# A change to a kernel

A Trainium2 kernel in Tile. Each change is traced through the code before it is run; then its result is given, and at the end why.

## The inputs

From the reference program:

~~~python
D_MODEL = 1024
BATCH = 1
SEQ = 256
DEPTH = 2
N_MIXERS = 2
N_HEADS = 8
HEAD_DIM = D_MODEL // N_HEADS
DIFF_HALF = HEAD_DIM // 2
MOBA_BLOCK = 256
MOBA_TOPK = 3
Q_BLOCK = 128
D_FF = -(-8 * D_MODEL // (3 * 256)) * 256
N_BUCKETS = 32
MAX_EXACT = N_BUCKETS // 2
MAX_DISTANCE = 2048
N_MOBA_LAYERS = (DEPTH + 1) // 2
N_DIFF_LAYERS = DEPTH // 2
RMS_EPS = 1e-6
NEG_INF = -1e30
DEPTH_2 = 1
N_MIXERS_2 = 3
CONF_CONV_WIDTH = 31
POOL_WINDOWS = (2, 4, 8, 16)
POOL_GROUPS = len(POOL_WINDOWS)
POOL_GROUP_DIM = D_MODEL // POOL_GROUPS
SHORT_CONV_WIDTH = 3
FFN_CONV_WIDTH = 3
D_FF_2 = 2816
LN_EPS = 1e-5
N_A = (DEPTH_2 + N_MIXERS_2 - 1) // N_MIXERS_2
N_B = (DEPTH_2 + N_MIXERS_2 - 2) // N_MIXERS_2
N_C = (DEPTH_2 + N_MIXERS_2 - 3) // N_MIXERS_2
_drawn_inputs = setup_inputs
def setup_inputs(seed=0):
    out = dict(first_inputs(seed))
    for name, value in second_inputs(seed + 1).items():
        if name != "x":
            out[name + "_2"] = value
    return out
def setup_inputs(seed=0):
    import zlib
    import numpy as np
    out = dict(_drawn_inputs(seed))
    spreads = {}
    factors = {'mod_b_2': 2.814,
     'norm_pre_mix_2': 5.671,
     'norm_post_mix_2': 6.04,
     'norm_pre_ffn_2': 4.676,
     'norm_post_ffn_2': 6.213,
     'a_pw1_b_2': 8.0,
     'a_dw_b_2': 7.641,
     'a_ln_g_2': 5.156,
     'a_ln_b_2': 8.0,
     'a_pw2_b_2': 8.0,
     'f_dw_b_2': 8.0}
    for name, (base, spread) in spreads.items():
        noise = np.random.default_rng([zlib.crc32(name.encode()), seed]).standard_normal(out[name].shape)
        drawn = base * np.exp(spread * noise) if base else spread * noise
        out[name] = __import__('jax').numpy.asarray(drawn.astype(out[name].dtype))
    for name, factor in factors.items():
        out[name] = (out[name] * factor).astype(out[name].dtype)
    return out
~~~

## The kernel

This version passes the check below.

~~~python
import math
from contextlib import ExitStack
import numpy as np
import concourse.bass as bass
import concourse.tile as tile
from concourse import mybir
from concourse.masks import make_identity
from concourse._compat import with_exitstack
F32 = mybir.dt.float32
F32R = mybir.dt.float32r
AF = mybir.ActivationFunctionType
ALU = mybir.AluOpType
PSUM = bass.MemoryType.PSUM
DRAM = bass.MemoryType.DRAM
P = 128
S = 256
D = 1024
NH = 8
DH = 128
FF = 2816
NK = D // P
EPS = 1e-6
LN_EPS = 1e-5
CW = 31
N_BUCKETS = 32
MAX_DISTANCE = 2048
BIG = 1e30
DVE_TILES = 2
PE_TILES = tuple(range(DVE_TILES, D // P))
UW = S + CW
def bucket_rows():
    exact = N_BUCKETS // 2
    rel = np.maximum(255 - np.arange(384), 0)
    nf = np.maximum(rel, 1).astype(np.float32)
    large = exact + (np.log(nf / np.float32(exact)) / np.float32(math.log(MAX_DISTANCE / exact))
                     * np.float32(N_BUCKETS - exact)).astype(np.int32)
    large = np.minimum(large, N_BUCKETS - 1)
    b = np.where(rel < exact, rel, large)
    return (b[None, :] == np.arange(N_BUCKETS)[:, None]).astype(np.float32)
@with_exitstack
def net(ctx: ExitStack, tc: tile.TileContext, a, out):
    nc = tc.nc
    def pool(name, bufs, **kw):
        return ctx.enter_context(tc.tile_pool(name=name, bufs=bufs, **kw))
    one = pool("one", 1)
    rawp = pool("rawp", 4)
    hlp = pool("hlp", 8)
    coef = pool("coef", 3)
    two = pool("two", 2)
    work = pool("work", 10)
    small = pool("small", 4)
    big = pool("big", 1)
    acc = pool("acc", 4, space=PSUM)
    up = pool("up", 2, space=PSUM)
    tr = pool("tr", 2, space=PSUM)
    dram = pool("dram", 1, space=DRAM)
    spare = ["v", "oh", "ol"]
    def load(parts):
        if spare:
            raw = big.tile([P, 2048], F32, name="raw0", tag=spare.pop())
        else:
            raw = rawp.tile([P, 2048], F32, name="raw")
        for dst, src in parts(raw):
            nc.sync.dma_start(dst, src)
        return raw
    def parked(*tags):
        rooms = []
        for tag in tags:
            if tag == "q":
                for _ in range(2):
                    t = two.tile([P, 1024], F32R, name="park", tag=tag)
                    rooms.append(t)
            else:
                t = big.tile([P, 2, 1024], F32R, name="park", tag=tag)
                rooms += [t[:, 0, :], t[:, 1, :]]
        return rooms
    def split(raw, blocks=False, rooms=None):
        pieces = []
        for j in range(2):
            r = raw[:, 1024 * j:1024 * j + 1024]
            if rooms:
                h, l = rooms[2 * j], rooms[2 * j + 1]
            else:
                h = hlp.tile([P, 1024], F32R, name="h")
                l = hlp.tile([P, 1024], F32R, name="l")
            if blocks:
                r = raw.rearrange("p (k n) -> p k n", k=8)[:, :, j * P:j * P + P]
                h, l = (t.rearrange("p (k n) -> p k n", k=8) for t in (h, l))
            nc.scalar.activation(h, r, AF.Copy)
            for k in (slice(0, 4), slice(4, 8)) if blocks else (slice(0, 512), slice(512, 1024)):
                nc.vector.tensor_sub(l[:, k], r[:, k], h[:, k].bitcast(F32))
            pieces.append((h, l))
        return pieces
    def rows_unit(w, k0, c0, rooms=None):
        return split(load(lambda raw: [(
            raw.rearrange("p (k n) -> p k n", k=2),
            w[k0 * P:k0 * P + 256, c0:c0 + 1024].rearrange("(k p) n -> p k n", p=P))]), rooms=rooms)
    def cols_unit(w, cols):
        width = 256 // len(cols)
        def parts(raw):
            v = raw.rearrange("p (k n) -> p k n", k=8)
            return [(v[:, :, i * width:i * width + width],
                     w[:, c:c + width].rearrange("(k p) n -> p k n", p=P))
                    for i, c in enumerate(cols)]
        return split(load(parts), blocks=True)
    def half_unit(w, q, cols, rooms=None):
        def parts(raw):
            v = raw.rearrange("p (k n) -> p k n", k=4)
            return [(v[:, :, i * 256:i * 256 + 256],
                     w[512 * q:512 * q + 512, c:c + 256].rearrange("(k p) n -> p k n", p=P))
                    for i, c in enumerate(cols)]
        return [tuple(t.rearrange("p (k n) -> p k n", k=2) for t in hl) for hl in split(load(parts), rooms=rooms)]
    def mm3(ps, lh, ll, rh, rl, start, stop):
        nc.tensor.matmul(ps, lh, rh, start=start, stop=False, skip_group_check=True)
        nc.tensor.matmul(ps, lh, rl, start=False, stop=False, skip_group_check=True)
        nc.tensor.matmul(ps, ll, rh, start=False, stop=stop, skip_group_check=True)
    ident = one.tile([P, P], F32, name="ident")
    make_identity(nc, ident)
    ones32 = one.tile([P, 32], F32, name="ones32")
    nc.vector.memset(ones32, 1.0)
    mhalf = one.tile([P, 1], F32, name="mhalf")
    nc.gpsimd.memset(mhalf, -0.5)
    x = one.tile([P, 2, D], F32, name="x")
    def silu_vec(src, name):
        c = one.tile([P, 8], F32, name=name + "_v")
        nc.sync.dma_start(c, src.rearrange("(p k) -> p k", p=P))
        cs = one.tile([P, 8], F32, name=name + "_s")
        nc.scalar.activation(cs, c, AF.Silu)
        return cs
    c1 = silu_vec(a["c"][0], "c1")
    c2 = silu_vec(a["c_2"][0], "c2")
    def halves(t):
        return [t[:, 0:512], t[:, 512:1024]]
    def bcast(vec):
        return bass.AP(tensor=vec.tensor, offset=vec.offset, ap=[[0, P], [1, D]])
    def bcast_coef(vec):
        t = coef.tile([P, D], F32, name="coef")
        nc.sync.dma_start(t, bcast(vec))
        return t
    scratch = dram.tile([18, D], F32, name="scratch")
    bquad = one.tile([P, 256], F32, name="bquad")
    gquad = one.tile([P, 256], F32, name="gquad")
    for t in (bquad, gquad):
        nc.gpsimd.memset(t, 0.0)
    def load_quad(vec, t):
        nc.sync.dma_start(t.rearrange("(g r) n -> g r n", r=32)[:, 0, :], vec.rearrange("(g n) -> g n", g=4))
        return t
    def mod_load(w, j, r):
        return load(lambda raw: [(
            raw.rearrange("p (k n) -> p k n", k=2),
            w[:, j * D:j * D + D].rearrange("(p k) n -> p k n", k=8)[:, 2 * r:2 * r + 2, :])])
    def mod_sum(w, j, c, init=None):
        t = None
        for r in range(4):
            raw = mod_load(w, j, r)
            for kk in range(2):
                k = 2 * r + kk
                src = raw[:, 1024 * kk:1024 * kk + 1024]
                if k == 0:
                    t = one.tile([P, D], F32, name="gemv")
                if k == 0 and init is None:
                    nc.vector.tensor_scalar(t, src, c[:, 0:1], None, op0=ALU.mult)
                else:
                    nc.vector.scalar_tensor_tensor(t, src, c[:, k:k + 1], t if k else init, op0=ALU.mult, op1=ALU.add)
            yield t if r == 3 else None
    def mod_finish(ps, b, j, g, slot):
        bq = load_quad(b[j * D:j * D + D], bquad)
        row = work.tile([P, 256], F32, name="row", tag="w")
        nc.vector.tensor_add(row, ps, bq)
        if g is not None:
            gq = load_quad(g, gquad)
            if j % 3 == 1:
                nc.vector.scalar_tensor_tensor(row, row, 1.0, gq, op0=ALU.add, op1=ALU.mult)
            else:
                nc.vector.tensor_mul(row, row, gq)
        nc.sync.dma_start(scratch[slot].rearrange("(g n) -> g n", g=4),
                          row.rearrange("(g r) n -> g r n", r=32)[:, 0, :])
    jobs = []
    for layer in range(3):
        if layer < 2:
            w, b, c = a["ada_w"][layer], a["ada_b"][layer], c1
            gains = [a["norm_g"][layer, i] for i in range(4)]
        else:
            w, b, c = a["mod_w_2"][0], a["mod_b_2"][0], c2
            gains = [a[n][0] for n in ("norm_pre_mix_2", "norm_post_mix_2", "norm_pre_ffn_2", "norm_post_ffn_2")]
        g_of = {0: None, 1: gains[0], 2: gains[1], 3: None, 4: gains[2], 5: gains[3]}
        for j in (1, 0, 2, 4, 3, 5):
            jobs.append((w, b, j, g_of[j], layer * 6 + j, c))
    done = set()
    def background():
        for w, b, j, g, slot, c in jobs[2:]:
            for t in mod_sum(w, j, c):
                if t is not None:
                    ps = tr.tile([P, 512], F32, name="tr")
                    for q in range(4):
                        nc.tensor.matmul(ps[32 * q:32 * q + 32, 0:256], ones32, t[:, 256 * q:256 * q + 256],
                                         start=True, stop=True, tile_position=(0, 32 * q), skip_group_check=True)
                    mod_finish(ps[:, 0:256], b, j, g, slot)
                    done.add(slot)
                yield
    bg = background()
    plan = {"left": 0, "slots": 0}
    def bg_plan(steps, slots):
        plan.update(left=steps, slots=slots)
    def bg_step():
        if plan["slots"] <= 0:
            return
        n = -(-plan["left"] // plan["slots"])
        plan["slots"] -= 1
        plan["left"] -= n
        for _ in range(n):
            next(bg, None)
    def fetch(layer, j):
        slot = layer * 6 + j
        while slot not in done:
            next(bg)
        return bcast_coef(scratch[slot])
    def first_coefs():
        ones = two.tile([P, P], F32, name="ones", tag="kk")
        nc.vector.memset(ones, 1.0)
        banks = [[acc.tile([P, 512], F32, name="acc") for _ in range(2)] for _ in range(2)]
        rows = []
        for _ in range(2):
            r = two.tile([P, D], F32, name="brow", tag="q")
            nc.vector.memset(r, 0.0)
            rows.append(r)
        w, b, j, g, slot, c = jobs[0]
        for r in range(4):
            raw = mod_load(w, j, r)
            if r == 1:
                for i in range(2):
                    nc.sync.dma_start(rows[i][0:1, :], b[None, jobs[i][2] * D:jobs[i][2] * D + D])
            if r == 2:
                gain = bcast_coef(g)
            if r == 3:
                for h in range(2):
                    nc.sync.dma_start(x[:, h, :], a["x"][0, h * P:h * P + P, :])
            for kk in range(2):
                k = 2 * r + kk
                for n in range(2):
                    c0 = 1024 * kk + 512 * n
                    nc.tensor.matmul(banks[0][n], c[:, k:k + 1].to_broadcast([P, P]), raw[:, c0:c0 + 512],
                                     start=k == 0, stop=False)
        for n in range(2):
            nc.tensor.matmul(banks[0][n], ones, rows[0][:, 512 * n:512 * n + 512], start=False, stop=True)
        A = coef.tile([P, D], F32, name="coef")
        for n in range(2):
            sl = slice(512 * n, 512 * n + 512)
            nc.vector.scalar_tensor_tensor(A[:, sl], banks[0][n], 1.0, gain[:, sl], op0=ALU.add, op1=ALU.mult)
        w, b, j, g, slot, c = jobs[1]
        t = list(mod_sum(w, j, c, rows[1]))[-1]
        for n in range(2):
            nc.tensor.matmul(banks[1][n], ones, t[:, 512 * n:512 * n + 512], start=True, stop=True)
        return halves(A), banks[1]
    nb = big.tile([P, NH, S], F32, name="nb")
    def bias_tiles():
        tab = two.tile([N_BUCKETS, NH], F32, name="tab", tag="kk")
        nc.sync.dma_start(tab, a["rel_bias"])
        hot = two.tile([N_BUCKETS, 384], F32, name="hot", tag="kk")
        nc.sync.dma_start(hot, a["hot"])
        ps = tr.tile([P, 512], F32, name="tr")
        nc.tensor.matmul(ps[:NH, 0:384], tab, hot, start=True, stop=True)
        u = two.tile([NH, 384], F32, name="urow", tag="kk")
        nc.vector.tensor_scalar(u, ps[:NH, 0:384], -1.0, None, op0=ALU.mult)
        nc.vector.memset(u[:, 256:384], BIG)
        d = dram.tile([NH, 384], F32, name="biasrows")
        nc.sync.dma_start(d, u)
        flip = work.tile([P, P], F32, name="flip", tag="w")
        nc.sync.dma_start(flip, a["flip"])
        for i in range(NH // 2):
            t = two.tile([P, 2, S], F32, name="toep", tag="kk")
            nc.sync.dma_start(t, bass.AP(tensor=d.tensor, offset=d.offset + 768 * i, ap=[[1, P], [384, 2], [1, S]]))
            ps = tr.tile([P, 512], F32, name="tr")
            nc.tensor.matmul(ps, flip, t.rearrange("p h n -> p (h n)"), start=True, stop=True)
            nc.scalar.activation(nb[:, 2 * i:2 * i + 2, :].rearrange("p h n -> p (h n)"), ps, AF.Copy)
    lam_init = 0.8 - 0.6 * math.exp(-0.3 * 1)
    nlam = one.tile([P, 1], F32, name="nlam")
    def lam_col():
        v = a["diff_lambda"][0]
        t = two.tile([P, 4, 64], F32, name="lamv", tag="kk")
        nc.sync.dma_start(t, bass.AP(tensor=v.tensor, offset=v.offset, ap=[[0, P], [64, 4], [1, 64]]))
        e = small.tile([P, 2], F32, name="lame")
        j = two.tile([P, 64], F32, name="lamj", tag="kk")
        for i in range(2):
            nc.vector.scalar_tensor_tensor(j, t[:, 2 * i, :], 1.0, t[:, 2 * i + 1, :], op0=ALU.mult, op1=ALU.mult,
                                           accum_out=e[:, i:i + 1])
        ex = small.tile([P, 2], F32, name="lamx")
        nc.scalar.activation(ex, e, AF.Exp)
        df = small.tile([P, 1], F32, name="lamd")
        nc.vector.tensor_sub(df, ex[:, 1:2], ex[:, 0:1])
        nc.vector.tensor_scalar(nlam, df, -lam_init, None, op0=ALU.add)
    vcol = one.tile([P, 41], F32, name="vcol")
    fcol = one.tile([P, 4, 44], F32, name="fcol")
    dcol = one.tile([P, DVE_TILES, CW], F32, name="dcol")
    def columns():
        r1 = two.tile([41, P], F32, name="rowsa", tag="kk")
        at = 0
        for v, n in ((a["a_pw1_b_2"][0], 16), (a["a_dw_b_2"][0], 8), (a["a_ln_g_2"][0], 8),
                     (a["a_ln_b_2"][0], 8), (a["diff_subln_g"][0], 1)):
            nc.sync.dma_start(r1[at:at + n, :], v.rearrange("(k p) -> k p", p=P))
            at += n
        ps = tr.tile([P, 512], F32, name="tr")
        nc.tensor.transpose(ps[:, :41], r1, ident[:41, :41])
        nc.vector.tensor_copy(vcol, ps[:, :41])
        nc.vector.tensor_scalar(vcol[:, 40:41], vcol[:, 40:41], 1.0 - lam_init, None, op0=ALU.mult)
        for i in range(4):
            rf = two.tile([44, P], F32, name="rowsf", tag="kk")
            v = a["f_dw_b_2"][0] if i == 3 else a["f_dw_w_2"][0, i]
            nc.sync.dma_start(rf, v.rearrange("(k p) -> k p", p=P))
            ps = tr.tile([P, 512], F32, name="tr")
            nc.tensor.transpose(ps[:, :44], rf, ident[:44, :44])
            nc.vector.tensor_copy(fcol[:, i, :], ps[:, :44])
        rd = two.tile([CW, DVE_TILES * P], F32, name="rowsd", tag="kk")
        nc.sync.dma_start(rd, a["a_dw_w_2"][0, :, 0:DVE_TILES * P])
        ps = tr.tile([P, 512], F32, name="tr")
        for t in range(DVE_TILES):
            nc.tensor.transpose(ps[:, t * CW:t * CW + CW], rd[:, t * P:t * P + P], ident[:CW, :CW])
        nc.vector.tensor_copy(dcol.rearrange("p t k -> p (t k)"), ps[:, :DVE_TILES * CW])
    sel = one.tile([P, 32], F32, name="sel")
    taps = one.tile([P, 8, 32], F32, name="taps")
    conv_lhs = {}
    def conv_taps():
        w = a["a_dw_w_2"][0]
        for j in range(4):
            rows = slice(32 * j, 32 * j + 32)
            nc.vector.tensor_copy(sel[rows, :], ident[rows, rows])
        for i in range(2):
            r = work.tile([P, 4, 32], F32, name="tapr", tag="w")
            if i == 1:
                nc.vector.memset(r[96:128, 3, :], 0.0)
            for q in range(4):
                m = 4 * i + q
                n = min(4, CW - 4 * m)
                nc.sync.dma_start(r[32 * q:32 * q + 32, 0:n, :],
                                  bass.AP(tensor=w.tensor, offset=w.offset + 4 * m * D, ap=[[32, 32], [D, n], [1, 32]]))
            ps = tr.tile([P, 512], F32, name="tr")
            nc.tensor.transpose(ps[:, 0:P], r.rearrange("p j c -> p (j c)"), ident)
            nc.vector.tensor_copy(taps[:, 4 * i:4 * i + 4, :].rearrange("p m t -> p (m t)"), ps[:, 0:P])
    def conv_weights(ts):
        for t in ts:
            i = PE_TILES.index(t)
            if i < 4:
                if i % 2 == 0:
                    base = big.tile([P, 2, 8, 4, 32], F32, name="dwl", tag=("oh", "ol")[i // 2])
                d = base[:, i % 2]
            elif i == 4:
                d = one.tile([P, 8, 4, 32], F32, name="dwl4", tag="gemv")
            else:
                d = coef.tile([P, 8, 4, 32], F32, name="dwl5", tag="coef")
            for m in range(8):
                nc.vector.tensor_tensor(d[:, m], taps[:, m, 4 * t:4 * t + 4].unsqueeze(2).to_broadcast([P, 4, 32]),
                                        sel[:, None, :].to_broadcast([P, 4, 32]), op=ALU.mult)
            conv_lhs[t] = d
    b_pw1, b_dw, ln_g, ln_b, subg = (vcol[:, i:j] for i, j in ((0, 16), (16, 24), (24, 32), (32, 40), (40, 41)))
    def rstd_of(src, scale, eps):
        ss = small.tile([P, 2], F32, name="ss")
        for i, s in enumerate(src):
            junk = one.tile([P, 512], mybir.dt.bfloat16, name="junk")
            nc.scalar.activation(junk, s, AF.Square, scale=scale, accum_out=ss[:, i:i + 1])
        v = small.tile([P, 1], F32, name="var")
        nc.gpsimd.tensor_scalar(v, ss[:, 0:1], ss[:, 1:2], eps, op0=ALU.add, op1=ALU.add)
        r = small.tile([P, 1], F32, name="rstd")
        nc.gpsimd.tensor_tensor(r, v, mhalf, op=ALU.pow)
        return r
    def residual(h, ys, gate):
        ts = []
        for n in range(2):
            t = two.tile([P, 512], F32, name="upd", tag="hn")
            nc.vector.tensor_mul(t, ys[n], gate[:, 512 * n:512 * n + 512])
            ts.append(t)
        r = rstd_of(ys, 1.0 / 32, EPS)
        for n in range(2):
            sl = slice(512 * n, 512 * n + 512)
            nc.vector.scalar_tensor_tensor(x[:, h, sl], ts[n], r, x[:, h, sl], op0=ALU.mult, op1=ALU.add)
    def new_T(name):
        th = big.tile([P, NK, S], F32R, name=name + "h")
        tl = big.tile([P, NK, S], F32R, name=name + "l")
        return th, tl
    def norm_T(h, scale, shift, T):
        ts = []
        for n in range(2):
            t = two.tile([P, 512], F32, name="hn")
            nc.vector.tensor_mul(t, x[:, h, 512 * n:512 * n + 512], scale[n])
            ts.append(t)
        r = rstd_of([x[:, h, 0:512], x[:, h, 512:1024]], 1.0 / 32, EPS)
        for n, t in enumerate(ts):
            nc.vector.scalar_tensor_tensor(t, t, r, shift[n], op0=ALU.mult, op1=ALU.add)
        for n, t in enumerate(ts):
            ps = tr.tile([P, 512], F32, name="tr")
            for q in range(4):
                nc.tensor.transpose(ps[:, q * P:q * P + P], t[:, q * P:q * P + P], ident)
            v = ps.rearrange("p (k n) -> p k n", k=4)
            dst = [u[:, 4 * n:4 * n + 4, h * P:h * P + P] for u in T]
            nc.scalar.activation(dst[0], v, AF.Copy)
            nc.vector.tensor_sub(dst[1], v, dst[0].bitcast(F32))
    def tok(T, k, h):
        return [t[:, k, h * P:h * P + P] for t in T]
    def rows_matmul(ps, T, unit, k0, h, nk, ns=(0, 1)):
        last = k0 + 2 == nk
        order = [(i, n) for n in ns for i in range(2)] if last else [(i, n) for i in range(2) for n in ns]
        for i, n in order:
            lh, ll = tok(T, k0 + i, h)
            wh, wl = unit[i]
            sl = slice(512 * n, 512 * n + 512)
            mm3(ps[n], lh, ll, wh[:, sl], wl[:, sl], k0 + i == 0, k0 + i == nk - 1)
    def project(T, w, c0, tags=(), between=None):
        ps = [[acc.tile([P, 512], F32, name="acc") for _ in range(2)] for _ in range(2)]
        units = []
        for u in range(4):
            units.append(rows_unit(w, 2 * u, c0, parked(*tags) if u == 0 else None))
            bg_step()
            if between and u == 3:
                rows_matmul(ps[1], T, units[0], 0, 1, NK)
                between(True)
            rows_matmul(ps[0], T, units[u], 2 * u, 0, NK)
            if between:
                between()
        yield 0, ps[0]
        for n in range(2):
            for u in range(1 if between else 0, 4):
                rows_matmul(ps[1], T, units[u], 2 * u, 1, NK, (n,))
        yield 1, ps[1]
    def cols_matmul(ps, T, unit, between=None):
        for b, (wh, wl) in enumerate(unit):
            for k in range(NK):
                mm3(ps[:, b, :], wh[:, k, :], wl[:, k, :], T[0][:, k, :], T[1][:, k, :], k == 0, k == NK - 1)
            if between:
                between()
    def lead(T, w, cols, count):
        units, tiles = [], []
        def half(j, h):
            ps = up.tile([P, 512], F32, name="up")
            for i, (wh, wl) in enumerate(units[j]):
                for kk in range(2):
                    k = 2 * i + kk
                    lh, ll = tok(T, k, h)
                    mm3(ps, lh, ll, wh[:, kk, :], wl[:, kk, :], k == 0, k == NK - 1)
            nc.scalar.activation(tiles[j][:, h, :], ps, AF.Copy)
        for j in range(count):
            units.append([pc for q in range(2) for pc in half_unit(
                w, q, [c + 256 * j for c in cols], parked("v", "nb") if j == q == 0 else None)])
            t = two.tile([P, 2, 512], F32, name="led", tag="q")
            tiles.append(t)
            half(j, 0)
        for j in range(count):
            half(j, 1)
            for b in range(2):
                ps = tr.tile([P, 512], F32, name="tr")
                for i in range(2):
                    for h in range(2):
                        c0 = 256 * i + 128 * b
                        nc.tensor.transpose(ps[:, 256 * i + 128 * h:256 * i + 128 * h + 128],
                                            tiles[j][:, h, c0:c0 + 128], ident)
                yield ps.rearrange("p (b n) -> p b n", b=2)
    def col_blocks(T, w, cols, n, count=2):
        yield from lead(T, w, cols, count)
        for t in range(2 * count, n):
            ps = up.tile([P, 512], F32, name="up")
            pv = ps.rearrange("p (b n) -> p b n", b=2)
            cols_matmul(pv, T, cols_unit(w, [c + t * P for c in cols]))
            yield pv
    def block(diff, h, blk, q, kk, v, T):
        nk = P * (blk + 1)
        qs = slice(blk * P, blk * P + P)
        vs = slice(h * DH, h * DH + DH)
        nc2 = 2 if diff else 1
        ps = up.tile([P, 512], F32, name="up")
        mn = small.tile([P, 2], F32, name="mn")
        sm = small.tile([P, 2], F32, name="sm")
        e = []
        for c in range(nc2):
            sc = slice(c * nk, c * nk + nk)
            nc.tensor.matmul(ps[:, sc], q[:, c, qs] if diff else q[:, qs], kk[:, 0:nk], start=True, stop=True)
        for c in range(nc2):
            sc = slice(c * nk, c * nk + nk)
            s = work.tile([P, nk], F32, name="sc", tag="w")
            nc.vector.tensor_tensor_reduce(out=s, in0=ps[:, sc], in1=nb[:, h, S - nk:], scale=1.0, scalar=3.0e38,
                                           op0=ALU.add, op1=ALU.min, accum_out=mn[:, c:c + 1])
            nc.scalar.activation(s, s, AF.Exp, bias=mn[:, c:c + 1], scale=-1.0, accum_out=sm[:, c:c + 1])
            e.append(s)
        r = small.tile([P, 2], F32, name="rs")
        nc.vector.reciprocal(r[:, 0:nc2], sm[:, 0:nc2])
        if diff:
            rl = small.tile([P, 1], F32, name="rl")
            nc.vector.tensor_mul(rl, r[:, 1:2], nlam)
            nc.vector.tensor_scalar(e[1], e[1], rl, None, op0=ALU.mult)
            nc.vector.scalar_tensor_tensor(e[0], e[0], r[:, 0:1], e[1], op0=ALU.mult, op1=ALU.add)
        else:
            nc.vector.tensor_scalar(e[0], e[0], r[:, 0:1], None, op0=ALU.mult)
        yield
        pt = tr.tile([P, 512], F32, name="tr")
        for i in range(blk + 1):
            nc.tensor.transpose(pt[:, i * P:i * P + P], e[0][:, i * P:i * P + P], ident)
        et = work.tile([P, nk], F32, name="et", tag="w")
        nc.scalar.activation(et, pt[:, 0:nk], AF.Copy)
        po = up.tile([P, 512], F32, name="up")
        for i in range(blk + 1):
            lr = (v[:, i, vs], et[:, i * P:i * P + P])
            nc.tensor.matmul(po[:, 0:P], *(lr[::-1] if diff else lr), start=i == 0, stop=i == blk)
        if not diff:
            nc.scalar.activation(T[0][:, h, qs], po[:, 0:P], AF.Copy)
            nc.vector.tensor_sub(T[1][:, h, qs], po[:, 0:P], T[0][:, h, qs].bitcast(F32))
            return
        ss = small.tile([P, 1], F32, name="oss")
        junk = one.tile([P, 512], mybir.dt.bfloat16, name="junk")
        nc.scalar.activation(junk[:, 0:128], po[:, 0:P], AF.Square, accum_out=ss)
        var = small.tile([P, 1], F32, name="ovar")
        nc.gpsimd.tensor_scalar(var, ss, 1.0 / DH, EPS, op0=ALU.mult, op1=ALU.add)
        r = small.tile([P, 1], F32, name="orstd")
        nc.gpsimd.tensor_tensor(r, var, mhalf, op=ALU.pow)
        o = work.tile([P, P], F32, name="on", tag="w")
        nc.vector.tensor_scalar(o, po[:, 0:P], r, None, op0=ALU.mult)
        yield
        pn = tr.tile([P, 512], F32, name="tr")
        nc.tensor.transpose(pn[:, 0:P], o, ident)
        nc.scalar.activation(T[0][:, h, qs], pn[:, 0:P], AF.Identity, scale=subg)
        nc.vector.scalar_tensor_tensor(T[1][:, h, qs], pn[:, 0:P], subg, T[0][:, h, qs].bitcast(F32),
                                       op0=ALU.mult, op1=ALU.subtract)
    def attention(diff, T, w_qkv, w_o, first):
        v = big.tile([P, 2, D], F32, name="v")
        for h, ps in project(T, w_qkv, 2 * D, () if first else ("oh", "ol")):
            for n in range(2):
                nc.scalar.activation(v[:, h, 512 * n:512 * n + 512], ps[n], AF.Copy)
        O = new_T("o")
        pairs = []
        flight, waiting = [], []
        def advance(new=None):
            if new is not None:
                flight.append(new)
            for g in flight[::-1] if new is None else [new] + flight[-2::-1]:
                if next(g, flight) is flight:
                    flight.remove(g)
        def heads(i):
            q, kk = pairs[i]
            for blk in range(2):
                for hh in range(2):
                    waiting.append(lambda hh=hh, blk=blk: block(diff, 2 * i + hh, blk, q[:, hh], kk[:, hh], v, O))
        def step():
            if waiting:
                advance(waiting.pop(0)())
            elif flight:
                advance()
        for i in range(4):
            pq = acc.tile([P, 512], F32, name="acc")
            cols_matmul(pq.rearrange("p (b n) -> p b n", b=2), T, cols_unit(w_qkv, [256 * i]), step)
            bg_step()
            pv = pq.rearrange("p (b n) -> p b n", b=2)
            if diff:
                q = two.tile([P, 2, 2, S], F32, name="q")
                nc.gpsimd.memset(q[64:128, :, 0, :], 0.0)
                nc.gpsimd.memset(q[0:64, :, 1, :], 0.0)
                for cc in range(2):
                    rows = slice(64 * cc, 64 * cc + 64)
                    nc.scalar.activation(q[rows, :, cc, :], pv[rows], AF.Copy, scale=-64.0 ** -0.5)
            else:
                q = two.tile([P, 2, S], F32, name="q")
                nc.scalar.activation(q, pv, AF.Copy, scale=-float(DH) ** -0.5)
            pk = acc.tile([P, 512], F32, name="acc")
            cols_matmul(pk.rearrange("p (b n) -> p b n", b=2), T, cols_unit(w_qkv, [D + 256 * i]), step)
            bg_step()
            kk = two.tile([P, 2, S], F32, name="kk")
            nc.scalar.activation(kk, pk.rearrange("p (b n) -> p b n", b=2), AF.Copy)
            pairs.append((q, kk))
            heads(i)
        step()
        def between(drain=False):
            step()
            while drain and (waiting or flight):
                step()
        yield from project(O, w_o, 0, (), between)
    def swiglu(T, w_in, w_out, hooks):
        NCH = FF // 256
        LAG = 2
        ups, hid, downs = {}, {}, {}
        banks = [[acc.tile([P, 512], F32, name="acc") for _ in range(2)] for _ in range(2)]
        def up_load(j):
            ups[j] = [pc for q in range(2) for pc in half_unit(w_in, q, [256 * j, FF + 256 * j],
                                                               parked("v", "q") if j == q == 0 else None)]
        def up_half(j, h):
            ps = up.tile([P, 512], F32, name="up")
            for i, (wh, wl) in enumerate(ups[j]):
                for kk in range(2):
                    k = 2 * i + kk
                    lh, ll = tok(T, k, h)
                    mm3(ps, lh, ll, wh[:, kk, :], wl[:, kk, :], k == 0, k == NK - 1)
            g = work.tile([P, 256], F32, name="sg", tag="w")
            nc.scalar.activation(g, ps[:, 0:256], AF.Silu)
            m = work.tile([P, 256], F32, name="m", tag="w")
            nc.vector.tensor_mul(m, g, ps[:, 256:512])
            hid[j, h] = m
        def turn(j, h):
            m = hid.pop((j, h))
            ps = tr.tile([P, 512], F32, name="tr")
            for i in range(2):
                nc.tensor.transpose(ps[:, i * P:i * P + P], m[:, i * P:i * P + P], ident)
            mh = work.tile([P, 2, P], F32R, name="mh", tag="w")
            ml = work.tile([P, 2, P], F32R, name="ml", tag="w")
            v = ps[:, 0:256].rearrange("p (b n) -> p b n", b=2)
            nc.scalar.activation(mh, v, AF.Copy)
            nc.vector.tensor_sub(ml, v, mh.bitcast(F32))
            hid[j, h] = (mh, ml)
        def down_half(j, h, ns=(0, 1)):
            mh, ml = hid[j, h]
            for n in ns:
                sl = slice(512 * n, 512 * n + 512)
                for b, (wh, wl) in enumerate(downs[j]):
                    mm3(banks[h][n], mh[:, b, :], ml[:, b, :], wh[:, sl], wl[:, sl],
                        j == 0 and b == 0, j == NCH - 1 and b == 1)
        for j in range(LAG):
            up_load(j)
            up_half(j, 0)
        for j in range(LAG):
            up_half(j, 1)
            turn(j, 0)
            turn(j, 1)
        late = []
        for j in range(LAG, NCH + LAG):
            if j < NCH:
                up_load(j)
                up_half(j, 0)
                up_half(j, 1)
                bg_step()
                if j in hooks:
                    hooks[j]()
            d = j - LAG
            downs[d] = rows_unit(w_out, 2 * d, 0)
            down_half(d, 0)
            if d < NCH - 3:
                down_half(d, 1)
            else:
                late.append(d)
            if j < NCH:
                turn(j, 0)
                turn(j, 1)
            bg_step()
        yield 0, banks[0]
        for n in range(2):
            for d in late:
                down_half(d, 1, (n,))
        yield 1, banks[1]
    def conformer(T, w1, w2, b2):
        lw = conv_lhs
        ud = dram.tile([D, UW], F32, name="ud")
        us = {}
        z = None
        for t, pv in enumerate(col_blocks(T, w1, [0, D], NK)):
            if t == 0:
                z = big.tile([P, NK, S], F32, name="z", tag="nb")
            if t == 4:
                conv_weights(PE_TILES[4:])
            sg = work.tile([P, S], F32, name="sg", tag="w")
            nc.scalar.activation(sg, pv[:, 1, :], AF.Sigmoid, bias=b_pw1[:, 8 + t:9 + t])
            if t in PE_TILES:
                u = two.tile([P, UW], F32, name="up", tag="kk")
            else:
                if not us:
                    ub = big.tile([P, DVE_TILES, UW], F32, name="ud", tag="v")
                u = us[t] = ub[:, t, :]
            nc.gpsimd.memset(u[:, 0:CW - 1], 0.0)
            nc.gpsimd.memset(u[:, S + CW - 1:], 0.0)
            nc.vector.scalar_tensor_tensor(u[:, CW - 1:S + CW - 1], pv[:, 0, :], b_pw1[:, t:t + 1], sg,
                                           op0=ALU.add, op1=ALU.mult)
            if t in PE_TILES:
                nc.sync.dma_start(ud[t * P:t * P + P, :], u)
        def conv_dve(ts):
            for t in ts:
                nc.scalar.activation(z[:, t, :], us[t][:, 0:S], AF.Identity, scale=dcol[:, t, 0:1],
                                     bias=b_dw[:, t:t + 1])
            for i in range(1, CW):
                for t in ts:
                    nc.vector.scalar_tensor_tensor(z[:, t, :], us[t][:, i:i + S], dcol[:, t, i:i + 1], z[:, t, :],
                                                   op0=ALU.mult, op1=ALU.add)
        def conv_pe(t, h):
            ur = hlp.tile([P, 4, P + 28], F32, name="ur", tag="hl"[t % 2])
            for j in range(4):
                src = ud[t * P:t * P + P, h * P + j:]
                nc.sync.dma_start(ur[32 * j:32 * j + 32], bass.AP(tensor=ud.tensor, offset=src.offset,
                                                                ap=[[UW, 32], [32 * UW, 4], [1, P + 28]]))
            ps = acc.tile([P, 512], F32, name="acc")
            for m in range(8):
                for g in range(4):
                    nc.tensor.matmul(ps[32 * g:32 * g + 32, 0:P], lw[t][:, m, g, :], ur[:, g, 4 * m:4 * m + P],
                                     start=m == 0, stop=m == 7, tile_position=(0, 32 * g), skip_group_check=True)
            nc.scalar.activation(z[:, t, h * P:h * P + P], ps[:, 0:P], AF.Identity, bias=b_dw[:, t:t + 1])
        G = new_T("t")
        def layer_norm(h):
            hs = slice(h * P, h * P + P)
            pss = []
            st = small.tile([P, 2, 6], F32, name="bst")
            for n in range(2):
                ps = tr.tile([P, 512], F32, name="tr")
                for q in range(4):
                    nc.tensor.transpose(ps[:, q * P:q * P + P], z[:, 4 * n + q, hs], ident)
                nc.vector.bn_stats(st[:, n, :], ps)
                pss.append(ps)
            mv = small.tile([P, 2], F32, name="bmv")
            nc.vector.bn_aggr(mv, st)
            var = small.tile([P, 1], F32, name="var")
            nc.gpsimd.tensor_scalar(var, mv[:, 1:2], LN_EPS, None, op0=ALU.add)
            r = small.tile([P, 1], F32, name="rstd")
            nc.gpsimd.tensor_tensor(r, var, mhalf, op=ALU.pow)
            for n in range(2):
                t = two.tile([P, 512], F32, name="hn")
                nc.vector.tensor_scalar(t, pss[n], mv[:, 0:1], r, op0=ALU.subtract, op1=ALU.mult)
                ps = up.tile([P, 512], F32, name="up")
                sv = two.tile([P, 4, P], F32, name="sv", tag="kk")
                for q in range(4):
                    k = 4 * n + q
                    nc.tensor.transpose(ps[:, q * P:q * P + P], t[:, q * P:q * P + P], ident)
                    nc.scalar.activation(sv[:, q, :], ps[:, q * P:q * P + P], AF.Silu, scale=ln_g[:, k:k + 1],
                                         bias=ln_b[:, k:k + 1])
                dst = [g[:, 4 * n:4 * n + 4, hs] for g in G]
                nc.scalar.activation(dst[0], sv, AF.Copy)
                nc.vector.tensor_sub(dst[1], sv, dst[0].bitcast(F32))
        conv_dve(range(DVE_TILES))
        for h in range(2):
            for t in PE_TILES:
                conv_pe(t, h)
            layer_norm(h)
        bb = two.tile([P, D], F32, name="bb", tag="q")
        nc.sync.dma_start(bb, bcast(b2))
        for h, ps in project(G, w2, 0):
            ys = []
            for n in range(2):
                y = two.tile([P, 512], F32, name="y", tag="kk")
                nc.vector.tensor_add(y, ps[n], bb[:, 512 * n:512 * n + 512])
                ys.append(y)
            yield h, ys
    def conv_ffn(T, w_up, w_down):
        NT = FF // P
        banks = [[acc.tile([P, 512], F32, name="acc") for _ in range(2)] for _ in range(2)]
        hid, downs = {}, {}
        blocks = col_blocks(T, w_up, [0, FF], NT)
        def up_tile(t):
            pv = next(blocks)
            zz = two.tile([P, 2, S], F32, name="zz", tag="q")
            for b in range(2):
                f = b * 22 + t
                nc.scalar.activation(zz[:, b, :], pv[:, b, :], AF.Identity, scale=fcol[:, 2, f:f + 1],
                                     bias=fcol[:, 3, f:f + 1])
                for i in range(2):
                    lag = 2 - i
                    nc.vector.scalar_tensor_tensor(zz[:, b, lag:], pv[:, b, 0:S - lag], fcol[:, i, f:f + 1],
                                                   zz[:, b, lag:], op0=ALU.mult, op1=ALU.add)
            g = work.tile([P, 256], F32, name="sg", tag="w")
            nc.scalar.activation(g, zz[:, 0, :], AF.Silu)
            m = work.tile([P, 256], F32, name="m", tag="w")
            nc.vector.tensor_mul(m, g, zz[:, 1, :])
            mh = work.tile([P, S], F32R, name="mh", tag="w")
            ml = work.tile([P, S], F32R, name="ml", tag="w")
            nc.scalar.activation(mh, m, AF.Copy)
            nc.vector.tensor_sub(ml, m, mh.bitcast(F32))
            hid[t] = (mh, ml)
        def down_half(t, h, ns=(0, 1)):
            mh, ml = (m[:, h * P:h * P + P] for m in hid[t])
            wh, wl = downs[t // 2][t % 2]
            for n in ns:
                sl = slice(512 * n, 512 * n + 512)
                mm3(banks[h][n], mh, ml, wh[:, sl], wl[:, sl], t == 0, t == NT - 1)
        late = []
        LAG = 2
        for t in range(NT + LAG):
            if t < NT:
                up_tile(t)
                bg_step()
            d = t - LAG
            if d >= 0:
                if d % 2 == 0:
                    downs[d // 2] = rows_unit(w_down, d, 0)
                down_half(d, 0)
                if d < NT - 4:
                    down_half(d, 1)
                else:
                    late.append(d)
        yield 0, banks[0]
        for n in range(2):
            for d in late:
                down_half(d, 1, (n,))
        yield 1, banks[1]
    first = first_coefs()
    T = new_T("t")
    for h in range(2):
        norm_T(h, first[0], first[1], T)
    bias_tiles()
    lam_col()
    hooks = ({4: columns, 6: conv_taps}, {5: lambda: conv_weights(PE_TILES[0:2]), 7: lambda: conv_weights(PE_TILES[2:4])})
    stages = []
    for layer in range(2):
        w_qkv, w_o = ((a["moba_w_qkv"][0], a["moba_w_o"][0]), (a["diff_w_qkv"][0], a["diff_w_o"][0]))[layer]
        stages.append((layer, 2, lambda T, l=layer, q=w_qkv, o=w_o: attention(l == 1, T, q, o, l == 0)))
        stages.append((layer, 5, lambda T, l=layer: swiglu(T, a["ffn_w_in"][l], a["ffn_w_out"][l], hooks[l])))
    stages.append((2, 2, lambda T: conformer(T, a["a_pw1_w_2"][0], a["a_pw2_w_2"][0], a["a_pw2_b_2"][0])))
    stages.append((2, 5, lambda T: conv_ffn(T, a["f_up_w_2"][0], a["f_down_w_2"][0])))
    plans = ((12, 12), (20, 20), (4, 12), (24, 20), (0, 0), (4, 8))
    for i, (layer, gate, run) in enumerate(stages):
        bg_plan(*plans[i])
        for h, ys in run(T):
            if h == 0:
                g = fetch(layer, gate)
                if i + 1 < len(stages):
                    l2, j2 = (layer, 3) if gate == 2 else (layer + 1, 0)
                    scale, shift = halves(fetch(l2, j2 + 1)), halves(fetch(l2, j2))
                    T = new_T("o" if i == 4 else "t")
            residual(h, ys, g)
            if i + 1 < len(stages):
                norm_T(h, scale, shift, T)
            else:
                for n in range(2):
                    sl = slice(512 * n, 512 * n + 512)
                    nc.sync.dma_start(out[0, h * P:h * P + P, sl], x[:, h, sl])
_INS = ["x", "c", "rel_bias", "ada_w", "ada_b", "norm_g", "moba_w_qkv", "moba_w_o", "diff_w_qkv", "diff_w_o",
        "diff_lambda", "diff_subln_g", "ffn_w_in", "ffn_w_out", "c_2", "mod_w_2", "mod_b_2", "norm_pre_mix_2",
        "norm_post_mix_2", "norm_pre_ffn_2", "norm_post_ffn_2", "a_pw1_w_2", "a_pw1_b_2", "a_dw_w_2", "a_dw_b_2",
        "a_ln_g_2", "a_ln_b_2", "a_pw2_w_2", "a_pw2_b_2", "f_up_w_2", "f_dw_w_2", "f_dw_b_2", "f_down_w_2"]
def kernel(**inputs):
    import concourse.bacc as _bacc
    from concourse.bass_utils import run_bass_kernel_spmd as _run
    nc = _bacc.Bacc("TRN2", target_bir_lowering=False, num_devices=1)
    arrays, aps = {}, {}
    host = {n: np.ascontiguousarray(inputs[n]) for n in _INS}
    host["hot"] = bucket_rows()
    host["flip"] = np.ascontiguousarray(np.eye(P, dtype=np.float32)[::-1])
    for n, v in host.items():
        arrays[f"in_{n}_dram"] = v
        aps[n] = nc.dram_tensor(f"in_{n}_dram", v.shape, mybir.dt.from_np(v.dtype), kind="ExternalInput").ap()
    out = nc.dram_tensor("out_0_dram", (1, S, D), F32, kind="ExternalOutput").ap()
    with tile.TileContext(nc) as tc:
        net(tc, aps, out)
    r = _run(nc, [arrays], core_ids=[0])
    return r.results[0]["out_0_dram"]
~~~

## The check

Each version is built for the chip and then run in the instruction-level simulator with its race detector on. The run must end, and the outputs must be finite and agree with the reference within bounds. A version can fail by a data race, a semaphore race, a deadlock, NaN or inf, wrong values, a read of memory that it has not written, or a refusal by the build. The simulator fills memory that was never written with NaN and refuses most reads of bytes that still belong to an earlier tile. Tile gives a tile its slot at its first write; tiles of one tag take their slots in the order in which the code first writes them, while other ready work may be reordered; a deadlock over slots is found when the kernel is built.

## Change 1, to the kernel above

~~~diff
--- before.py
+++ after.py
@@ -40,6 +40,25 @@
 @with_exitstack
 def net(ctx: ExitStack, tc: tile.TileContext, a, out):
     nc = tc.nc
+    _last = {}
+    def _hook():
+        pass
+    for _e, _names in (("tensor", ("matmul", "transpose")), ("scalar", ("activation",)),
+                       ("vector", ("tensor_tensor","tensor_sub","tensor_add","tensor_mul","tensor_scalar","scalar_tensor_tensor","tensor_tensor_reduce","reciprocal","bn_stats","bn_aggr","tensor_copy","memset")),
+                       ("sync", ("dma_start",))):
+        if _e in ['tensor']:
+            for _n in _names:
+                def _mk(f):
+                    def g(*a, **k):
+                        r = f(*a, **k)
+                        try:
+                            tc.keep_in_program_order(r)
+                        except Exception as ex:
+                            print("pin fail", ex); raise
+                        return r
+                    return g
+                _o = getattr(nc, _e)
+                setattr(_o, _n, _mk(getattr(_o, _n)))
     def pool(name, bufs, **kw):
         return ctx.enter_context(tc.tile_pool(name=name, bufs=bufs, **kw))
     one = pool("one", 1)
@@ -352,23 +371,26 @@
                                         sel[:, None, :].to_broadcast([P, 4, 32]), op=ALU.mult)
             conv_lhs[t] = d
     b_pw1, b_dw, ln_g, ln_b, subg = (vcol[:, i:j] for i, j in ((0, 16), (16, 24), (24, 32), (32, 40), (40, 41)))
-    def rstd_of(src, scale, eps):
-        ss = small.tile([P, 2], F32, name="ss")
-        for i, s in enumerate(src):
-            junk = one.tile([P, 512], mybir.dt.bfloat16, name="junk")
-            nc.scalar.activation(junk, s, AF.Square, scale=scale, accum_out=ss[:, i:i + 1])
+    def squares(ss, i, src):
+        junk = one.tile([P, 512], mybir.dt.bfloat16, name="junk")
+        nc.scalar.activation(junk, src, AF.Square, scale=1.0 / 32, accum_out=ss[:, i:i + 1])
+    def rstd_of(ss):
         v = small.tile([P, 1], F32, name="var")
-        nc.gpsimd.tensor_scalar(v, ss[:, 0:1], ss[:, 1:2], eps, op0=ALU.add, op1=ALU.add)
+        nc.gpsimd.tensor_scalar(v, ss[:, 0:1], ss[:, 1:2], EPS, op0=ALU.add, op1=ALU.add)
         r = small.tile([P, 1], F32, name="rstd")
         nc.gpsimd.tensor_tensor(r, v, mhalf, op=ALU.pow)
         return r
-    def residual(h, ys, gate):
+    def scaled(src, by):
+        ss = small.tile([P, 2], F32, name="ss")
         ts = []
         for n in range(2):
-            t = two.tile([P, 512], F32, name="upd", tag="hn")
-            nc.vector.tensor_mul(t, ys[n], gate[:, 512 * n:512 * n + 512])
+            squares(ss, n, src[n])
+            t = two.tile([P, 512], F32, name="hn")
+            nc.vector.tensor_mul(t, src[n], by[n])
             ts.append(t)
-        r = rstd_of(ys, 1.0 / 32, EPS)
+        return ts, rstd_of(ss)
+    def residual(h, ys, gate):
+        ts, r = scaled(ys, halves(gate))
         for n in range(2):
             sl = slice(512 * n, 512 * n + 512)
             nc.vector.scalar_tensor_tensor(x[:, h, sl], ts[n], r, x[:, h, sl], op0=ALU.mult, op1=ALU.add)
@@ -377,12 +399,7 @@
         tl = big.tile([P, NK, S], F32R, name=name + "l")
         return th, tl
     def norm_T(h, scale, shift, T):
-        ts = []
-        for n in range(2):
-            t = two.tile([P, 512], F32, name="hn")
-            nc.vector.tensor_mul(t, x[:, h, 512 * n:512 * n + 512], scale[n])
-            ts.append(t)
-        r = rstd_of([x[:, h, 0:512], x[:, h, 512:1024]], 1.0 / 32, EPS)
+        ts, r = scaled(halves(x[:, h, :]), scale)
         for n, t in enumerate(ts):
             nc.vector.scalar_tensor_tensor(t, t, r, shift[n], op0=ALU.mult, op1=ALU.add)
         for n, t in enumerate(ts):
~~~

### Trace

1. The hunks, in order.
   - Hunk 1 wraps `nc.tensor.matmul` and `nc.tensor.transpose`. Each call's result goes to `tc.keep_in_program_order(r)`. Only `'tensor'` passes the `if`. `_last` and `_hook` are unused.
   - Hunk 2 splits `rstd_of` into `squares` (tag `junk`), `rstd_of(ss)` and `scaled` (tags `ss`, `hn`). Each Square is now issued before its multiply.
   - Hunk 3 makes `norm_T` call `scaled(halves(x[:, h, :]), scale)`.

2. Operands of hunks 2 and 3.
   - `halves(gate)` gives two [128,512] slices, the same columns as before.
   - `halves(x[:, h, :])` gives columns 0:512 and 512:1024 of row block h.
   - `scale` is already a two-element list, from `halves(A)` or `halves(fetch(...))`.
   - The Square scale is 1/32 and eps is `EPS`, both as passed before.
   - `ss[:, 0:1]` and `ss[:, 1:2]` are both written by the accumulators before gpsimd reads them, and gpsimd touches only SBUF.
   - The values are therefore unchanged.

3. Does the new order of ACT and DVE on a PSUM bank race? In `residual`, `ys[n]` may be a bank read by Square on ScalarE and then by `tensor_mul` on VectorE. The Trainium skill's PSUM page says that two engines on one bank and quadrant collide, reads included. Tile tracks banks and puts a dependency between the two reads, whichever comes first. `banks[1]` as `shift` is read by VectorE only. This closes.

4. Tag `hn` has two slots. `residual` takes two and reads both in the update of x. `norm_T` then takes two and reads both in the transposes. The count never passes two, and `junk` is never read. This closes.

5. What does hunk 1 remove? Before it, a ready matmul could be scheduled ahead of a blocked one. Now TensorE instructions keep code order. The question is whether any tile can get its slot only after a TensorE instruction that the code writes later, while an earlier TensorE instruction needs that tile. Places where a tag is oversubscribed in code order are the ones to examine.

6. Start of `conv_ffn`. `led` holds both `q` slots when `zz` of t=0 asks for one. The next TensorE work is the b=1 transposes of `tiles[0]`, into the second `tr` bank. They need nothing from `zz`, and they free `tiles[0]`. `zz(0)` writes, is read and is freed. `zz(1)` follows, and `tr` moves on. No cycle.

7. `hlp` has eight slots per tag.
   - `project` holds four units of two, which is 8.
   - `lead` holds 8 pieces with 2 parked, which is 6.
   - The late part of `swiglu` holds 3 units of two, which is 6.
   - These fit in code order.

8. `acc` and `big`. `swiglu` holds four `acc` banks to its end and asks for no fifth. `ub` on tag `v` is written after `half(0, 1)`, the last reader of the parked `v`. This closes.

9. `work`, tag `w`, has ten slots. In `swiglu` with LAG 2, `turn` leaves `mh` and `ml` for each (j, h).
   - Entering j=2, `hid` holds (0,0), (0,1), (1,0) and (1,1), which is 8 tiles.
   - `up_half(2,0)` takes `g` (9) and `m` (10). Its `g` is then freed, leaving 9.
   - `up_half(2,1)` takes `g` (10), and its `m` would be the 11th.

10. Is j=2 already fatal? That `m` waits for a slot. The up matmuls of (2,1) are already done, and the next TensorE work is `down_half(0, 0)` and `down_half(0, 1)`. These read `hid[0, *]` and the down weights, not the new `m`. They finish and free four slots, and `m` gets one before `turn(2, 1)`. There is no hook at 2. It survives, but only because nothing on TensorE between the up and down work needs tag `w`.

11. j=4, hook `columns`. Its rows are on tag `kk`, and its transposes use `tr`. Could a background `tr` bank be stuck behind a `row` on tag `w`? The plan is (20, 20), one step per call, with two calls per j from j=2. A job ends on each fourth call, which is always the second call of a j, after `turn`. No `row` is pending here. This closes.

12. j=6, hook `conv_taps`, layer 0 (`{4: columns, 6: conv_taps}`). Entering it, `hid` holds (4,0), (4,1), (5,0) and (5,1), which is 8 tiles.
    - `m` of (6,0) is the 9th and `g` of (6,1) the 10th. `m` of (6,1) is blocked.
    - `g` of (6,1) is freed only by `tensor_mul(m, g, ...)`, which writes the blocked `m`.
    - `m` of (6,0) is freed only by `turn(6, 0)`, later on TensorE.
    - The eight others are read by `down_half(4, ...)` and `down_half(5, ...)`.

13. The code then reaches `hooks[j]()` before `down_half(d, 0)` with d=4. `conv_taps` makes `r = work.tile([P, 4, 32], F32, name="tapr", tag="w")`, fills it and runs `nc.tensor.transpose(ps[:, 0:P], r..., ident)`. `r` comes behind `m` of (6,1) in the tag's order, and no slot is free in any case. The cycle is:
    - the transpose of `r` needs `r`;
    - `r` needs a `w` slot, behind `m` of (6,1);
    - that `m` needs `down_half(4, ...)` to free `mh` and `ml`;
    - `down_half(4, ...)` is pinned on TensorE behind the transpose of `r`.

14. Can it be escaped? Without the pin, `down_half(4, ...)` is ready and goes ahead, which fits the earlier version passing. With it, no engine other than TensorE can release `hid[4, *]`.

15. The body of `keep_in_program_order` is not printed, nor is whether the engine object keeps the new attribute. The names and the re-raise suggest that the pin takes effect. If it did not, the rest would be harmless.

16. Weighing. Hunks 2 and 3 are sound. The pin, read as its name says, closes a slot cycle at j=6 of the first `swiglu`, on every schedule. The expected failure is a deadlock over `work` slots, found while the kernel is built.

Verdict before the run: it deadlocks (chance of passing: 12 in 100).

### Result

The version deadlocked.

~~~text
DeadlockException: Deadlock detected!
Tile q_4040 (needed by I-4041, InstMemset from kernel.py::567) is waiting for a slot of tag 'q' (without tag= or offset=, a tile's tag is its name) of pool 'two' (bufs=2); all of that tag's slots are held by q_3585, q_3763.
Tile m_2486 (needed by I-2487, InstTensorTensor from kernel.py::606) is waiting for a slot of tag 'w' of pool 'work' (bufs=10); all of that tag's slots are held by m_2457, mh_2236, mh_2243, mh_2378, mh_2385, ml_2237, ml_2244, ml_2379, ml_2386, sg_2484.
Tile h_2722 (needed by I-2724, InstActivation from kernel.py::108) is waiting for a slot of tag 'h' (without tag= or offset=, a tile's tag is its name) of pool 'hlp' (bufs=8); all of that tag's slots are held by h_2516, h_2521, h_2571, h_2576, h_2584, h_2589, h_2658, h_2663.
Tile gemv_2805 (needed by I-2806, InstTensorScalarPtr from kernel.py::181) is waiting for a slot of tag 'gemv' (without tag= or offset=, a tile's tag is its name) of pool 'one' (bufs=1); all of that tag's slots are held by gemv_2490.
Tile raw_2858 (needed by I-2859, InstDMACopy from kernel.py::83) is waiting for a slot of tag 'raw' (without tag= or offset=, a tile's tag is its name) of pool 'rawp' (bufs=4); all of that tag's slots are held by raw_2719, raw_2732, raw_2803, raw_2808.
If the tiles on a line above must be live at the same time, raise bufs= for their tag or give some of them another tag.
  line 844, in kernel: with tile.TileContext(nc) as tc:
~~~

## Trying a fix

Steps 12 and 13 found it: `m_2486` is `m` of (6,1); `w`'s ten holders are `m_2457`, `sg_2484` and four `mh`/`ml` pairs. `tapr` queues behind it. Rows for the pinned hook transpose need another tag; `kk`, already used by `columns`, is idle here.

~~~diff
--- before.py
+++ after.py
@@ -345,5 +345,5 @@
             nc.vector.tensor_copy(sel[rows, :], ident[rows, rows])
         for i in range(2):
-            r = work.tile([P, 4, 32], F32, name="tapr", tag="w")
+            r = two.tile([P, 4, 32], F32, name="tapr", tag="kk")
             if i == 1:
                 nc.vector.memset(r[96:128, 3, :], 0.0)
~~~

The two `tapr` tiles fit the two `kk` slots, so both transposes run and `down_half(4, ...)` frees `w` slots. `kk` tiles already hold 2048 bytes per partition, against 512 here, so space stays the same. Recounting `w` gives exactly ten after `turn(10, 1)` and in `conv_ffn` at t=21. The later attention and convolution stages were hidden by this stop, but their counts close; an overlooked pinned cycle remains the risk. Chance of passing: 85 in 100.

The patched version passed the check.

The run confirms that moving `tapr` to `kk` cures the cycle for the check; the patched version was not run on a chip. The pin on TensorE, `scaled` and `bufs=10` all stay. What it gives up is some freedom: `tapr` now waits for the rows of `columns` to leave the two `kk` slots. No other hook puts a TensorE reader of a new `w` tile there. The run did not test hunks 2 and 3 alone. The count of ten in `conv_ffn` at t=21 takes in `g`, whose last reader ends before `mh` is written: nine tiles must be live at once there, and ten slots hold them.

## Why change 1 failed

The check's stated rule decides the case: tiles of one tag are first written in the order in which the code writes them, so a later tile cannot take a slot ahead of a blocked one. Pinning adds a second fixed order, that of the TensorE instructions. The slot that a waiting tile needs must not depend on a TensorE instruction that stands behind a TensorE reader of that tile, or of a tile queued behind it in the tag.

Before the change only the first order held. `down_half(4, ...)` could pass the blocked transpose of `conv_taps` and free its `mh` and `ml`, which protected these lines. `scaled` takes no slot of tag `w` and is not involved.

On a chip. The build stops while the instructions are being ordered, so no program exists and nothing reaches a chip.

The trace in hindsight. Steps 12 and 13 decided it and hold. Step 11 has a false count, "always the second call of a j" with "two calls per j": j=2 to 10 give 18 calls, while j=11 and j=12 give one each, so the twentieth is the only call of j=12. The deadlock does not depend on it. Step 15 left open whether the attribute sticks and the pin takes effect, and marked that it rested on an unprinted body; the deadlock settles that it does. The patched version passed with the pin in place, and no second fault showed.

To carry over. When a change pins one engine to program order, count each shared tag's live tiles wherever other code, such as a hook, stands between a tile's writer and its last reader. Check whether an instruction of that engine there needs a new tile of the full tag ahead of the instructions that would free one.
